# A change to a kernel

A Trainium2 kernel in raw Bass. Each change is traced through the code before it is run; then its result is given, and at the end why.

## The inputs

From the reference program:

~~~python
D_MODEL = 1024
BATCH = 1
SEQ = 256
DEPTH = 2
N_A = DEPTH // 2
N_B = DEPTH - N_A
D_FF = 2816
LRU_WIDTH = D_MODEL
LRU_BLOCKS = 4
LRU_BW = LRU_WIDTH // LRU_BLOCKS
CONV_W = 4
LRU_C = 8.0
N_HEADS = 16
HEAD_DIM = 64
D_ATTN = N_HEADS * HEAD_DIM
Q_BLOCK = 128
EPS = 1e-6
GRID_W = 64
CTX_LEN = 256
FOUR_GROUPS = 4
FOUR_GC = D_MODEL // 8
FOUR_WIDTH = FOUR_GROUPS * FOUR_GC
NA_HEADS = 8
NA_HEAD_DIM = D_MODEL // 16
NA_WIDTH = NA_HEADS * NA_HEAD_DIM
NA_WIN_ROWS = 8
NA_WIN_COLS = 16
POOL_SIZES = (2, 4, 8, 16)
POOL_GC = D_MODEL // len(POOL_SIZES)
MLP_HIDDEN = 4 * D_MODEL
N_MOD = 6
RMS_EPS = 1e-6
N_EVEN = (DEPTH + 1) // 2
N_ODD = DEPTH // 2
_drawn_inputs = setup_inputs
def setup_inputs(seed=0):
    out = dict(first_inputs(seed))
    for name, value in second_inputs(seed + 1).items():
        if name != "x":
            out[name + "_2"] = value
    return out
def setup_inputs(seed=0):
    import zlib
    import numpy as np
    out = dict(_drawn_inputs(seed))
    spreads = {}
    factors = {'ffn1_norm': 8.0,
     'mix_norm': 4.568,
     'a_b_r': 8.0,
     'a_b_i': 8.0,
     'kv_norm': 5.112,
     'k_norm': 8.0,
     'q_norm': 8.0,
     'ffn2_norm': 8.0,
     'norm1_g_2': 7.466,
     'norm2_g_2': 14.7,
     'q_norm_g_2': 24.853,
     'k_norm_g_2': 8.0,
     'rpb_2': 64.0,
     'pool_scale_2': 28.168}
    for name, (base, spread) in spreads.items():
        noise = np.random.default_rng([zlib.crc32(name.encode()), seed]).standard_normal(out[name].shape)
        drawn = base * np.exp(spread * noise) if base else spread * noise
        out[name] = __import__('jax').numpy.asarray(drawn.astype(out[name].dtype))
    for name, factor in factors.items():
        out[name] = (out[name] * factor).astype(out[name].dtype)
    return out
~~~

## The kernel

This version passes the check below. Parts that the changes do not touch are left out, as marked.

~~~python
from contextlib import ExitStack
import numpy as np
from concourse import bass, mybir
F32 = mybir.dt.float32
F32R = mybir.dt.float32r
ALU = mybir.AluOpType
ACT = mybir.ActivationFunctionType
AX_X = mybir.AxisListType.X
P = 128
D = 1024
T = 256
NC = D // P
# ... lines 13 to 17 left out
HD = 64
EPS = 1e-6
NMOD = 6
BIG = -1e30
UNIT = 1024
RING = 8
AHEAD = 6
LAG = 2
GROUPS = [(0, 0), (0, 1), (0, 4), (0, 5), (0, 2), (0, 3), (0, 6), (0, 7), (0, 8), (0, 9), (0, 10), (0, 11)]
# ... lines 27 to 50 left out
AT = {}
_n = 0
for _name, _count in PHASES:
    AT[_name] = _n
    _n += len(ORDER[_name]) if _name in ORDER else _count
UNITS = _n
# ... lines 57 to 78 left out
SMALL = ["ffn1_0", "ffn1_1", "mix_0", "mix_1", "kv", "ffn2_0", "ffn2_1", "n1_0", "n1_1", "n2_0", "n2_1",
         "cw0", "cw1", "cw2", "cw3", "cb", "br", "bi", "lam", "pscale"]
COL = {n: NC * i for i, n in enumerate(SMALL)}
COL["cond"] = NC * len(SMALL)
COL["bmod"] = COL["cond"] + 2 * NC
COL["kg"] = COL["bmod"] + 2 * NMOD * NC
COL["qg"], COL["qg2"], COL["kg2"] = COL["kg"] + 1, COL["kg"] + 2, COL["kg"] + 3
NSMALL = COL["kg"] + 4
CC = {"ident": 0, "ones": 128, "tri": 256, "headsum": 384, "stick": 512, "colmask": 896, "headbc": 960}
NCONST = CC["headbc"] + NC * P
NLATE = 1024 + 2 * P
# ... lines 90 to 96 stand in the diff
NORMS = "start ffn0 wout ffn1 ctx ffn2 wo ffn3 woe pool".split()
NRM = {n: i for i, n in enumerate(NORMS)}
NORM_BANK = {n: 0 for n in ("start", "wout", "ctx", "wo", "ffn3", "woe", "pool")}
PE_SUMS = ["ffn3"]
POOL_SUMS = {"ctx": 0}
# ... lines 102 to 110 stand in the diff
MOD_COL = 300
NA_PUMP = [AT["woe"] + _n for _n in (4, 5, 6, 7, 8, 9, 9, 10)]
GATE_UNITS = [AT["gates"] + _n for _n in (0, 1, 2, 4, 8, 9, 10, 11)]
R_UNITS = [AT["gates"] + _n for _n in (3, 6)]
I_UNITS = [AT["gates"] + _n for _n in (5, 7)]
STEPS = {"ffn0": 0, "ffn1": FFS, "ffn2": 2 * FFS, "ffn3": 3 * FFS, "mlp0": 4 * FFS, "mlp1": 4 * FFS + MLS}
class Signals:
    def __init__(self, sem):
# ... lines 119 to 129 left out
        self.unit_used = sem("unit_used")
        self.operand_hi = sem("operand_hi")
        self.operand_ready = sem("operand_ready")
        self.acc_ready = sem("acc_ready")
        self.acc_read = sem("acc_read")
# ... lines 135 to 139 left out
        self.ms_ready = sem("ms_ready")
# ... lines 141 to 170 left out
        self.mixed_in = sem("mixed_in")
        self.lru_tanh = sem("lru_tanh")
        self.lru_decay = sem("lru_decay")
        self.lru_m2 = sem("lru_m2")
        self.lru_sqrt = sem("lru_sqrt")
        self.lru_y = sem("lru_y")
        self.head_sq = sem("head_sq")
# ... lines 178 to 183 stand in the diff
        self.v_turned = sem("v_turned")
        self.v_out = sem("v_out")
        self.z_ready = sem("z_ready")
        self.z_masked = sem("z_masked")
        self.z_abs = sem("z_abs")
        self.e_ready = sem("e_ready")
        self.l_ready = sem("l_ready")
        self.sp_ready = sem("sp_ready")
        self.cum_ready = sem("cum_ready")
        self.w_arg = sem("w_arg")
        self.w_ready = sem("w_ready")
        self.o_ready = sem("o_ready")
# ... lines 196 to 211 left out
        self.tok_scale = sem("tok_scale")
# ... lines 213 to 226 left out
def build(nc, stream, x_in, ctx_in, small, consts, late, poolmat, tab, out):
    with ExitStack() as es:
# ... lines 229 to 231 left out
        w_hi = sb("w_hi", RING * UNIT, F32R)
        w_lo = sb("w_lo", RING * UNIT, F32R)
        x_t = sb("x", NC * T)
        u_hi_t = sb("u_hi", NC * 2 * T, F32R)
        u_lo_t = sb("u_lo", NC * 2 * T, F32R)
        hid_hi_t = sb("hid_hi", 2 * 512, F32R)
        hid_lo_t = sb("hid_lo", 2 * 512, F32R)
        rstd = sb("rstd", T)
# ... lines 240 to 244 left out
        buf = [sb(f"buf{n}", 2048) for n in range(5)]
        buf5 = sb("buf5", NC * (T + CONV - 1))
        psum = es.enter_context(nc.psum_tensor("psum", [P, 8, 512], F32))
        x = x_t[:, :].rearrange("p (k t) -> p k t", k=NC)
        u_hi = u_hi_t[:, :].rearrange("p (k t) -> p k t", k=NC)
        u_lo = u_lo_t[:, :].rearrange("p (k t) -> p k t", k=NC)
        u_hif = u_hi_t[:, :].bitcast(F32).rearrange("p (k t) -> p k t", k=NC)
# ... lines 252 to 263 left out
        ms, root_t = nrm[:, 0:512], nrm[:, 512:1024]
# ... lines 265 to 270 left out
        ident, ones, tri = (cst[:, CC[n]:CC[n] + P] for n in ("ident", "ones", "tri"))
# ... lines 272 to 275 left out
        def ck(t, k=NC):
            return t[:, :].rearrange("p (k t) -> p k t", k=k)
        def col(name, k=0, n=1):
            return prm[:, COL[name] + k:COL[name] + k + n]
        def ty(name, k=0, n=1):
            return tiny[:, TY[name] + k:TY[name] + k + n]
        def part(l, n, k=None, c=0):
            if k is None:
                return mod[:, l, NC * n:NC * (n + 1), c]
            return mod[:, l, NC * n + k, c:c + 1]
        def half(b):
            return slice(b * 512, (b + 1) * 512)
        def bank2(b):
            return psum[:, b, :].rearrange("p (k t) -> p k t", k=2)
        def over2(row):
            return row.unsqueeze(1).broadcast_to([P, 2, T])
        def sem(name):
            return es.enter_context(nc.semaphore(name))
        S = Signals(sem)
# ... lines 295 to 315 left out
        def _(pool):
            gp = nc.gpsimd
            def sum_squares(n):
                m = POOL_SUMS[NORMS[n]]
                for b in range(1, 4):
# ... lines 321 to 324 left out
                    gp.tensor_tensor(a, a, buf[4][:, half(b)], ALU.add).then_inc(S.pool_sum, 1)
                pool.wait_ge(S.pool_sum, 3 * m + 3)
                gp.tensor_tensor(buf[4][:, 0:T], buf[4][:, 0:T], buf[4][:, T:2 * T], ALU.add).then_inc(S.ctx_ssq, 1)
            pool.wait_ge(S.hi_ready, 4)
            pool.dma_start(cst[:, CC["tri"]:], consts[:, CC["tri"]:]).then_inc(S.mixer_consts_in, 16)
            for n, name in enumerate(NORMS):
                if name == "ctx":
                    pool.wait_ge(S.acc_ready, 4 * ACC["wout"] + 4)
                    pool.dma_start(buf[3][:, :], ctx_in).then_inc(S.ctx_in, 16)
                if name == "woe":
                    pool.wait_ge(S.acc_ready, 4 * ACC["ffn3"] + 4)
# ... lines 336 to 346 left out
        def _(act):
            sc = nc.scalar
            nxt = [0]
            def split_hi(c):
# ... lines 351 to 353 left out
                act.wait_ge(raw_landed[slot // 2], 16 * (c // RING + 1))
                before = [n for n in range(c - RING, -1, -RING) if n not in MOD_UNIT]
                if before:
                    act.wait_ge(S.unit_used, SPLIT[before[0]] + 1)
                u = slice(slot * UNIT, (slot + 1) * UNIT)
                sc.activation(w_hi[:, u], raw[:, u], ACT.Copy).then_inc(S.hi_ready, 1)
            def pump_to(last):
                while nxt[0] <= min(last, UNITS - 1):
                    split_hi(nxt[0])
                    nxt[0] += 1
            def x_updated(name, b):
# ... lines 365 to 367 left out
                else:
                    act.wait_ge(S.acc_read, 4 * RD[name] + b + 1)
            def square(n, src, b):
                if b == 0 and n:
                    act.wait_ge(S.ms_psum, n)
                sc.activation(buf[4][:, half(b)], src[:, half(b)], ACT.Square).then_inc(S.sq_ready, 1)
# ... lines 374 to 384 stand in the diff
                pump_to(early - 1)
                if norm and name in ROOTS:
                    root(name)
            def norm_only(name, early=0):
                for b in range(4):
                    x_updated(name, b)
                    square(NRM[name], x_t, b)
                pump_to(early - 1)
# ... lines 393 to 420 left out
            def mlp_hi(name, gain, b):
                x_updated(name, b)
                for k in (2 * b, 2 * b + 1):
                    sc.activation(u_hi[:, k, 0:T], x[:, k, :], ACT.Identity, scale=ty(gain, k)).then_inc(S.operand_hi, 1)
# ... lines 425 to 427 left out
            def sqrelu(name):
                c0, h0 = AT[name], STEPS[name]
                assert nxt[0] == c0 + AHEAD + 2
                last = min(end_of(name) + 4, UNITS)
# ... lines 432 to 450 left out
            def head_norm(name, t, pieces, w):
                for b in range(pieces):
                    act.wait_ge(S.acc_read, 4 * RD[name] + b + 1)
                    sc.activation(buf[4][:, half(b)], t[:, half(b)], ACT.Square).then_inc(S.head_sq, 1)
            def head_root(name, w):
                act.wait_ge(S.head_ms, HN[name] + 1)
                sc.activation(root_t[0:16, 0:w], ms[0:16, 0:w], ACT.Sqrt).then_inc(S.head_root, 1)
# ... lines 458 to 496 left out
            def r_tanh(n):
# ... lines 498 to 500 left out
                for k in (2 * n, 2 * n + 1):
                    sc.activation(tn[:, k, :], r[:, k, :], ACT.Tanh, bias=ty("sp4", k), scale=ty("sp4", k)).then_inc(S.lru_tanh, 1)
            def decay(n):
                act.wait_ge(S.lru_tanh, 2 * n + 2)
                for k in (2 * n, 2 * n + 1):
                    sc.activation(r[:, k, :], r[:, k, :], ACT.Exp, bias=ty("nsp4", k), scale=ty("nsp4", k)).then_inc(S.lru_decay, 1)
            def mult_root(b):
                act.wait_ge(S.lru_m2, b + 1)
                sc.activation(buf[4][:, half(b)], buf[4][:, half(b)], ACT.Sqrt).then_inc(S.lru_sqrt, 1)
            def gelu(b):
                act.wait_ge(S.acc_read, 4 * RD["gate"] + b + 1)
                sc.activation(buf[1][:, half(b)], buf[1][:, half(b)], ACT.Gelu_apprx_tanh).then_inc(S.gelu_done, 1)
# ... lines 513 to 554 left out
            gelu(2)
            gelu(3)
            pump_to(AT["wout"] + 3)
            pump_to(AT["wout"] + 5)
            y_hi(2)
            pump_to(AT["wout"] + 6)
            y_hi(3)
# ... lines 562 to 577 stand in the diff
            act.wait_ge(S.ms_ready, NRM["ctx"] + 1)
            sc.activation(root_t[:, T:2 * T], ms[:, T:2 * T], ACT.Sqrt).then_inc(S.root_ready, 1)
            swiglu("ffn2")
            gain_operand("mix_1", "ffn2", early=AT["q"] + AHEAD)
            pump_to(AT["q"] + 7)
            act.wait_ge(S.ms_psum, NRM["ffn2"] + 1)
            def q_square(b):
                act.wait_ge(S.acc_ready, 4 * ACC["q"] + b + 1)
                sc.activation(buf[4][:, (b % 2) * 512:(b % 2 + 1) * 512], psum[:, b, :], ACT.Square).then_inc(S.head_sq, 1)
            def q_head_root(name):
                act.wait_ge(S.head_ms, HN[name] + 1)
                sc.activation(q_root[0:16, :], q_ms[0:16, :], ACT.Sqrt).then_inc(S.head_root, 1)
# ... lines 590 to 594 left out
            act.wait_ge(S.head_sum, HN["qa"] + 1)
# ... lines 596 to 598 left out
            def decay_terms(g):
# ... lines 600 to 605 left out
                sc.activation(d, d, ACT.Exp, scale=-1.0).then_inc(S.e_ready, 1)
# ... lines 607 to 611 left out
            for g in range(NC):
# ... lines 613 to 619 left out
                sc.activation(u_hi[:, g, 0:T], psum[:, 5, T:2 * T], ACT.Copy).then_inc(S.operand_hi, 1)
# ... lines 621 to 626 left out
            act.wait_ge(S.ms_psum, NRM["ffn3"] + 1)
            for b in range(4):
                act.wait_ge(S.acc_read, 4 * RD["k2"] + b + 1)
                sc.activation(buf[4][:, half(b)], buf[1][:, half(b)], ACT.Square).then_inc(S.head_sq, 1)
# ... lines 631 to 633 left out
            act.wait_ge(S.head_sum, HN["k2"] + 1)
            for tt in range(2):
                act.wait_ge(S.acc_ready, 4 * ACC["fq2"] + tt + 1)
                sc.activation(buf[4][:, half(tt)], psum[:, tt, :], ACT.Copy).then_inc(S.f_out, 1)
# ... lines 638 to 677 left out
            def na_turn(i):
# ... lines 679 to 682 left out
                dst = pt[hh].rearrange("p (k q) -> p k q", k=4)[:, :, qt * P:(qt + 1) * P]
# ... lines 684 to 749 left out
        def _(dve):
# ... lines 751 to 753 left out
            def link(ins):
                chain[0] += 1
                ins.then_inc(S.dve_chain, 1)
                dve.wait_ge(S.dve_chain, chain[0])
# ... lines 758 to 773 left out
            def modulate(c, g, q):
# ... lines 775 to 789 left out
                first = macs[0]
                if ctx:
                    mac_done(accumulate(ctx_acc[n], w[0], 2 * q, 1))
                dve.wait_ge(S.mod_mac, first)
                ins = accumulate(acc, w[1], 2 * q + 1, 0)
                if ctx:
                    mac_done(ins)
                    dve.wait_ge(S.mod_mac, first + 1)
                    ins = accumulate(ctx_acc[n], w[1], 2 * q + 1, 1)
                ins.then_inc(S.lo_ready, 1)
            def pump_to(last):
                while nxt[0] <= min(last, UNITS - 1):
                    split_lo(nxt[0])
                    nxt[0] += 1
            def acc_ready(name, b):
                dve.wait_ge(S.acc_ready, 4 * ACC[name] + b + 1)
            def inverse(m, y):
                link(ve.reciprocal(y, m))
            def inverse_root(r, y):
                link(ve.tensor_tensor(y, r, y, ALU.mult))
                link(ve.scalar_tensor_tensor(r, r, -0.5, y, ALU.mult, ALU.mult))
                return ve.scalar_tensor_tensor(y, r, 1.5, y, ALU.add, ALU.mult)
            def rms(name):
                n = NRM[name]
                dve.wait_ge(S.ms_psum, n + 1)
                ve.tensor_scalar(ms[:, 0:T], psum[:, NORM_BANK.get(name, 7), 0:T], 1.0 / D, EPS, ALU.mult, ALU.add)\
                  .then_inc(S.ms_ready, 1)
                dve.wait_ge(S.ms_ready, n + 1)
# ... lines 818 to 820 left out
            def update_x(name, coef=None, banks=range(4)):
                for b in banks:
# ... lines 823 to 826 left out
                    else:
                        for k in (2 * b, 2 * b + 1):
                            ins = ve.scalar_tensor_tensor(x[:, k, :], bank2(b)[:, k % 2, :], coef(k), x[:, k, :],
                                                          ALU.mult, ALU.add)
                    ins.then_inc(S.acc_read, 1)
            def gain_operand_lo(op, gain, first=0, end=NC):
                for k in range(first, end):
                    dve.wait_ge(S.operand_hi, NC * OPS[op] + k + 1)
                    ve.scalar_tensor_tensor(u_lo[:, k, 0:T], x[:, k, :], col(gain, k), u_hif[:, k, 0:T],
                                            ALU.mult, ALU.subtract).then_inc(S.operand_ready, 1)
            def add_squares(name, b):
                dve.wait_ge(S.sq_ready, 4 * NRM[name] + b + 1)
                if b:
                    a = buf[4][:, half(0)]
# ... lines 841 to 847 stand in the diff
                        ve.scalar_tensor_tensor(x_t[:, half(b)], psum[:, b, :], coef, x_t[:, half(b)],
                                                ALU.mult, ALU.add).then_inc(S.acc_read, 1)
# ... lines 850 to 857 stand in the diff
                ve.tensor_tensor(u_lo[:, :, T:TS], part(l, 3).unsqueeze(2).broadcast_to([P, NC, 2]),
                                 u_hif[:, :, T:TS], ALU.subtract).then_inc(S.shift_lo, 1)
            def mlp_operand(op, gain, b):
                for k in (2 * b, 2 * b + 1):
                    dve.wait_ge(S.operand_hi, NC * OPS[op] + k + 1)
                    ve.scalar_tensor_tensor(u_lo[:, k, 0:T], x[:, k, :], ty(gain, k), u_hif[:, k, 0:T],
                                            ALU.mult, ALU.subtract).then_inc(S.operand_ready, 1)
            def normed_operand(op, gain, shift):
                v = ck(buf[3])
                for b in range(5):
# ... lines 868 to 871 left out
                    if b:
                        for k in (2 * b - 2, 2 * b - 1):
                            dve.wait_ge(S.operand_hi, NC * OPS[op] + k + 1)
                            ve.scalar_tensor_tensor(u_lo[:, k, 0:T], v[:, k, :], shift(k), u_hif[:, k, 0:T],
                                                    ALU.add, ALU.subtract).then_inc(S.operand_ready, 1)
            def decay_rates():
                dve.wait_ge(S.lam_exp, 1)
                e, den, q, q2, poly = (ty(n, n=NC) for n in ("e", "den", "q", "q2", "poly"))
# ... lines 880 to 888 left out
                ve.tensor_scalar(ty("sp4", n=NC), poly, 4.0, None, ALU.mult).then_inc(S.lam_ready, 1)
                ve.tensor_scalar(ty("nsp4", n=NC), poly, -4.0, None, ALU.mult).then_inc(S.lam_ready, 1)
# ... lines 891 to 916 left out
                    ve.scalar_tensor_tensor(cx[:, k, :], cx[:, k, :], ty("Gc", k), head_rs[:, T:2 * T],
                                            ALU.mult, ALU.mult).then_inc(S.ctx_full, 1)
# ... lines 919 to 922 left out
            def read_modulation(g, bank=6, at0=0):
                l, at = GROUPS[g][0], 4 * GROUPS[g][1]
# ... lines 925 to 928 left out
            def read_context_modulation(f):
                dve.wait_ge(S.ctx_summed, f + 1)
                for n, g in enumerate(CTX_GROUPS[f]):
                    at = 4 * GROUPS[g][1]
# ... lines 933 to 938 left out
            def scale_gain(dst, l, n, gain, c=0):
                link(ve.scalar_tensor_tensor(ty(dst, n=NC), part(l, n, c=c), 1.0, col(gain, n=NC), ALU.add, ALU.mult))
            def sqrelu(name):
                c0, h0 = AT[name], STEPS[name]
                assert nxt[0] == c0 + AHEAD + 2
                last = min(end_of(name) + 4, UNITS)
# ... lines 945 to 978 left out
            def head_norm(name, t, chunks, w, gain, b0, between=lambda: None):
                n = HN[name]
                dve.wait_ge(S.head_sum, n + 1)
                ve.tensor_scalar(ms[0:16, 0:w], psum[0:16, HEAD_BANK[name], 0:w], 1.0 / HD, EPS, ALU.mult, ALU.add)\
                  .then_inc(S.head_ms, 1)
                dve.wait_ge(S.head_ms, n + 1)
                inverse(ms[0:16, 0:w], head_rs[0:16, 0:w])
                dve.wait_ge(S.head_root, n + 1)
                inverse_root(root_t[0:16, 0:w], head_rs[0:16, 0:w]).then_inc(S.head_rs, 1)
                between()
                for b in range(chunks * w // 512):
                    dve.wait_ge(S.head_bc, HNP[name] + b + 1)
                    ve.scalar_tensor_tensor(t[:, half(b)], t[:, half(b)], col(gain), psum[:, b0 + b, :],
                                            ALU.mult, ALU.mult).then_inc(S.normed, 1)
# ... lines 993 to 997 left out
            ve.tensor_scalar(ty("brh", n=NC), col("br", n=NC), 0.5, None, ALU.mult).then_inc(S.lam_ready, 1)
            ve.tensor_scalar(ty("bih", n=NC), col("bi", n=NC), 0.5, None, ALU.mult).then_inc(S.lam_ready, 1)
# ... lines 1000 to 1043 left out
            def mult_square(b):
# ... lines 1045 to 1047 left out
                ve.scalar_tensor_tensor(buf[4][:, half(b)], buf[0][:, half(b)], 1.0, buf[4][:, half(b)],
                                        ALU.add, ALU.mult).then_inc(S.lru_m2, 1)
            def read_gate(b):
                acc_ready("gate", b)
                ve.tensor_tensor(ck(buf[1])[:, 2 * b:2 * b + 2, :], bank2(4 + b), over2(rstd[:, :]), ALU.mult)\
                  .then_inc(S.acc_read, 1)
# ... lines 1054 to 1064 left out
            def y_lo(b):
                dve.wait_ge(S.operand_hi, NC * OPS["y"] + 2 * b + 2)
                ve.tensor_tensor(u_lo[:, 2 * b:2 * b + 2, 0:T], ck(buf[1])[:, 2 * b:2 * b + 2, :],
                                 u_hif[:, 2 * b:2 * b + 2, 0:T], ALU.subtract).then_inc(S.operand_ready, 2)
# ... lines 1069 to 1095 left out
            y_lo(2)
            pump_to(AT["wout"] + 5)
            y_full(3)
            pump_to(AT["wout"] + 6)
            y_lo(3)
            pump_to(AT["ffn1"] + AHEAD - 1)
            update_and_operand("wout", "ffn1", "ffn2_0", 1.0)
# ... lines 1103 to 1131 stand in the diff
              .then_inc(S.ms_ready, 1)
            rc = head_rs[:, T:2 * T]
            dve.wait_ge(S.ms_ready, NRM["ctx"] + 1)
            inverse(ms[:, T:2 * T], rc)
            dve.wait_ge(S.root_ready, ROOTS["ctx"] + 1)
            link(inverse_root(root_t[:, T:2 * T], rc))
            swiglu("ffn2")
            update_and_operand("ffn2", "mix1", "mix_1", 0.5)
            pump_to(AT["q"] + AHEAD - 1)
            dve.wait_ge(S.ms_psum, NRM["ffn2"] + 1)
            ve.tensor_scalar(eps_ms, psum[:, 7, 0:T], EPS / D, EPS * EPS, ALU.mult, ALU.add).then_inc(S.ms_ready, 1)
            pump_to(AT["q"] + 7)
            def q_mean(name):
                dve.wait_ge(S.head_sum, HN[name] + 1)
                dve.wait_ge(S.ms_ready, NRM["ffn2"] + 1)
                ve.scalar_tensor_tensor(q_ms[0:16, :], psum[0:16, HEAD_BANK[name], 0:T], 1.0 / HD, eps_ms[0:16, :],
                                        ALU.mult, ALU.add).then_inc(S.head_ms, 1)
            def q_scale(name):
                dve.wait_ge(S.head_ms, HN[name] + 1)
                inverse(q_ms[0:16, :], head_rs[0:16, 0:T])
                dve.wait_ge(S.head_root, HN[name] + 1)
                inverse_root(q_root[0:16, :], head_rs[0:16, 0:T]).then_inc(S.head_rs, 1)
            def q_normed(name, b, spread):
                dve.wait_ge(S.head_bc, HNP[name] + b % 2 + 1)
                ve.scalar_tensor_tensor(buf[0][:, half(b)], buf[0][:, half(b)], col("qg"), psum[:, spread, :],
                                        ALU.mult, ALU.mult).then_inc(S.normed, 1)
            def q_read(b):
                dve.wait_ge(S.head_sq, HNP["qa"] + b + 1)
# ... lines 1160 to 1180 left out
            def softplus(g):
                dve.wait_ge(S.l_ready, g + 1)
                d = sp_slots[g % 3]
                ve.scalar_tensor_tensor(d, z_slots[g % 4], 0.0, d, ALU.max, ALU.add).then_inc(S.sp_ready, 1)
            def weight_argument(g):
# ... lines 1186 to 1188 left out
                ve.tensor_tensor(z[:, :, T:STICK], z[:, :, T:STICK], bank2(5)[:, 0, :].rearrange("p (h c) -> p h c", h=2),
                                 ALU.subtract).then_inc(S.w_arg, 1)
# ... lines 1191 to 1222 left out
            link(ve.tensor_tensor(ty("Gp", n=NC), part(1, 2), col("pscale", n=NC), ALU.mult))
# ... lines 1224 to 1262 left out
            def na_scores(i):
# ... lines 1264 to 1269 left out
                at = (h % 4) * 6 * HD + (2 - 2 * qt) * HD
# ... lines 1271 to 1279 left out
                ve.tensor_scalar(s, s, ty("na", a + 3), None, ALU.mult).then_inc(S.na_p, 1)
# ... lines 1281 to 1316 left out
            tok, tok_scale = ty("tok", n=8), ty("tok_scale", n=2)
# ... lines 1318 to 1333 left out
                    ins = ve.scalar_tensor_tensor(v, bank2(4 + g)[:, kk, :], ty("H1", 2 * g + kk), v, ALU.mult, ALU.add)
                ins.then_inc(S.pooled_full, 1)
            def pooled_lo(g):
                dve.wait_ge(S.pooled_hi, g + 1)
                ve.tensor_tensor(u_lo[:, 2 * g:2 * g + 2, 0:T], ck(buf[1])[:, 2 * g:2 * g + 2, :], u_hif[:, 2 * g:2 * g + 2, 0:T],
                                 ALU.subtract).then_inc(S.pooled_lo, 1)
# ... lines 1340 to 1364 left out
        def _(pe):
            te = nc.tensor
            def unit_ready(c, i=0):
                pe.wait_ge(S.lo_ready, RING * i + c + 1)
            def operand(name, k):
                pe.wait_ge(S.operand_ready, NC * OPS[name] + k + 1)
            def read(name, b):
                pe.wait_ge(S.acc_read, 4 * RD[name] + b + 1)
            def norm_sum(name):
                n = NRM[name]
                if name in PE_SUMS:
                    for k in range(NC):
                        pe.wait_ge(S.sq_ready, 4 * n + k // 2 + 1)
                        ins = te.matmul(psum[:, NORM_BANK.get(name, 7), 0:T], ones, buf[4][:, k * T:(k + 1) * T], start=k == 0,
                                        stop=k == NC - 1)
                    ins.then_inc(S.ms_psum, 1)
                    return
                if name in POOL_SUMS:
                    pe.wait_ge(S.ctx_ssq, 1)
                else:
                    pe.wait_ge(S.ssq_ready, DVE_SUMS[name] + 1)
                if n == 0:
                    pe.wait_ge(S.consts_in, 16)
                if name == "ctx":
                    pe.wait_ge(S.v_out, 1)
                te.matmul(psum[:, NORM_BANK.get(name, 7), 0:T], ones, buf[4][:, 0:T], start=True, stop=True)\
                  .then_inc(S.ms_psum, 1)
            def product(dst, c, at, hi, lo, first, last, begins=None):
                w = slice((c % RING) * UNIT + at, (c % RING) * UNIT + at + P)
                ins = te.matmul(dst, w_hi[:, w], hi, start=first, stop=False, skip_group_check=True)
                done = int(begun[0] != c) if begins is None else begins
                if done:
                    ins.then_inc(S.unit_used, done)
                    begun[0] = c
                te.matmul(dst, w_hi[:, w], lo, start=False, stop=False, skip_group_check=True)
                return te.matmul(dst, w_lo[:, w], hi, start=False, stop=last, skip_group_check=True)
            begun = [-1]
            def all_k(c, i, dst, w=T):
# ... lines 1403 to 1419 left out
            def one_k(c, i, hi, lo, b0, first, last, free=None):
                unit_ready(c, i)
                for n in range(NC):
# ... lines 1423 to 1425 left out
                    if last and n % 2:
                        ins.then_inc(S.acc_ready, 1)
                return ins
            def project(name, op, b0, free=None, hooks={}, first=0, end=NC, unit0=None):
                for k in range(first, end):
                    operand(op, k)
                    one_k((AT[name] if unit0 is None else unit0) + k - first, 0, u_hi[:, k, 0:T], u_lo[:, k, 0:T], b0, k == 0, k == NC - 1,
                          free if k == 0 else None)
                    if k in hooks:
                        hooks[k]()
# ... lines 1436 to 1467 left out
            def swiglu(name, norm):
# ... lines 1469 to 1472 left out
                first = [bank2(UP_BANK[j])[:, n, :] for j in range(2) for n in range(2)]
# ... lines 1474 to 1479 left out
                for j in range(2, 10):
                    up(unit_at(name, "up", j), 0, j, UP_BANK[j], h0)
                    if j == 2:
                        pe.wait_ge(S.ms_ready, NRM[norm] + 1)
# ... lines 1484 to 1498 left out
            def sqrelu(name, norm, between=None):
# ... lines 1500 to 1524 left out
                pe.wait_ge(S.ms_ready, NRM[norm] + 1)
                down(0, first=True)
                down(1)
                for j in range(3, MLS):
                    up_pair(j)
                    down(j - 1)
                    if j in SUM_AT[name]:
                        g = HOME[name][SUM_AT[name].index(j)]
                        pe.wait_ge(S.up_scaled, h0 + j + 1)
                        sum_modulation(g, MOD_ACC[g], last_unit(g), bank=4 + 2 * (j % 2), at=MOD_COL)
                down(MLS - 1, last=True)
# ... lines 1536 to 1542 stand in the diff
                    ins = te.matmul(psum[0:16, b, 0:w], headsum[:, first + m, :], sq[:, m * w:(m + 1) * w],
                                    start=m == 0, stop=m == chunks - 1)
                ins.then_inc(S.head_sum, 1)
            def head_spread(name, chunks, w, b0, free=lambda b: None, first=0):
                pe.wait_ge(S.head_rs, HN[name] + 1)
                per = 512 // w
                for m in range(chunks):
                    b = b0 + m // per
                    if m % per == 0:
                        free(m // per)
                    ins = te.matmul(psum[:, b, (m % per) * w:(m % per + 1) * w], headbc[:, first + m, :], head_rs[0:16, 0:w],
                                    start=m % per == 0, stop=True, skip_group_check=True)
                    if m % per == per - 1:
                        ins.then_inc(S.head_bc, 1)
            swiglu("ffn0", "start")
            project("rec", "mix0", 0, lambda b: read("ffn0", b), hooks={1: lambda: norm_sum("ffn0")})
            pe.wait_ge(S.ms_ready, NRM["ffn0"] + 1)
            pe.wait_ge(S.ctx_read, 1)
            def gate_chunk(k, done):
                unit_ready(GATE_UNITS[k])
                for n in range(NC):
                    ins = product(bank2(4 + n // 2)[:, n % 2, :], GATE_UNITS[k], n * P, u_hi[:, k, 0:T], u_lo[:, k, 0:T],
                                  k == 0 and n % 2 == 0, k == NC - 1, begins=done * (n == 0))
                    if k == NC - 1 and n % 2:
                        ins.then_inc(S.acc_ready, 1)
# ... lines 1568 to 1588 left out
            unit_ready(GATE_UNITS[7])
            for n in range(NC):
                for k in (6, 7):
                    ins = product(bank2(4 + n // 2)[:, n % 2, :], GATE_UNITS[k], n * P, u_hi[:, k, 0:T], u_lo[:, k, 0:T],
                                  False, k == NC - 1, begins=int(n == (0 if k == 6 else NC - 1)))
                if n % 2:
                    ins.then_inc(S.acc_ready, 1)
            begun[0] = GATE_UNITS[NC - 1]
# ... lines 1597 to 1619 stand in the diff
            norm_sum("ffn2")
            for m in range(4, NC):
                unit_ready(AT["q"] + m)
                for k in range(NC):
                    ins = product(qb[m], AT["q"] + m, k * P, u_hi[:, k, 0:T], u_lo[:, k, 0:T], k == 0 and m % 2 == 0,
                                  k == NC - 1)
                if m % 2:
                    ins.then_inc(S.acc_ready, 1)
                if m == 4:
                    head_sums("qa", buf[4], 4, T, lambda: None)
            qt_, kt_ = ck(buf[0]), ck(buf[1])
            head_spread("qa", 4, T, 6, lambda b: pe.wait_ge(S.ms_ready, NRM["ffn2"] + 1))
            head_sums("qb", buf[4], 4, T, lambda: pe.wait_ge(S.head_ms, HN["qa"] + 1), 4)
            def scores(g):
                pe.wait_ge(S.normed, HNP["qa" if g < 4 else "qb"] + 2)
# ... lines 1635 to 1644 left out
            def sums_after(g):
                pe.wait_ge(S.sp_ready, g + 1)
                if g == 0:
                    pe.wait_ge(S.head_ms, HN["qb"] + 1)
# ... lines 1649 to 1653 left out
                te.matmul(psum[:, 5, 0:T].rearrange("p (h c) -> p h c", h=2), tri, s[:, :, T:STICK], start=True, stop=True,
                          skip_group_check=True).then_inc(S.cum_ready, 1)
# ... lines 1656 to 1664 left out
            def out_products(k, blocks):
                c = AT["wo"] + k
                unit_ready(c)
                for n in blocks:
                    ins = product(bank2(n // 2)[:, n % 2, :], c, n * P, u_hi[:, k, 0:T], u_lo[:, k, 0:T],
                                  k == 0 and n % 2 == 0, k == NC - 1)
                    if k == NC - 1 and n % 2:
                        ins.then_inc(S.acc_ready, 1)
# ... lines 1673 to 1675 left out
            for g in range(NC):
# ... lines 1677 to 1681 left out
                if g:
                    if g == 1:
                        pe.wait_ge(S.normed, HNP["qb"] + 2)
# ... lines 1685 to 1692 left out
            for n in range(4):
# ... lines 1694 to 1697 left out
                for k in range(NC):
                    at = ((AT["k2"] + k // 2) % RING) * UNIT + ((k % 2) * 4 + n) * P
                    w, dst = slice(at, at + P), psum[:, 4 + n, T:2 * T]
                    te.matmul(dst, w_hi[:, w], u_hi[:, k, T:2 * T], start=k == 0, stop=False, skip_group_check=True)
                    te.matmul(dst, w_hi[:, w], u_lo[:, k, T:2 * T], start=False, stop=False, skip_group_check=True)
                    te.matmul(dst, w_lo[:, w], u_hi[:, k, T:2 * T], start=False, stop=False, skip_group_check=True)
                if n == 0:
                    norm_sum("ffn3")
            for k in range(NC):
                operand("even", k)
                for n in range(4):
                    ins = product(psum[:, 4 + n, 0:T], AT["k2"] + k // 2, ((k % 2) * 4 + n) * P, u_hi[:, k, 0:T],
# ... lines 1710 to 1723 stand in the diff
                    pe.wait_ge(S.late_in, 16)
                    pe.wait_ge(S.f_out, 2)
                    pe.wait_ge(S.normed, HNP["k2"] + 4)
                if g >= 2:
                    pe.wait_ge(S.dft1_out, g - 1)
                for qt in range(2):
                    at = qt * 512
                    ins = te.matmul(psum[:, 4 + g % 2, :], buf[4][:, at + g * P:at + (g + 1) * P],
                                    buf5[:, at:at + 512], start=qt == 0, stop=qt == 1)
# ... lines 1733 to 1741 left out
            def group_product(g):
# ... lines 1743 to 1745 left out
                else:
                    pe.wait_ge(S.head_ms, HN["q2"] + 1)
# ... lines 1748 to 1751 left out
            q2, k2 = ck(buf[0])[:, 4:8, :], ck(buf[1], 4)
            def na_scores(p):
                m, qt = p // 2, p % 2
                if p == 0:
                    pe.wait_ge(S.normed, HNP["q2"] + 2)
# ... lines 1757 to 1763 left out
            pe.wait_ge(S.ms_ready, NRM["ffn3"] + 1)
            for k in range(NC):
# ... lines 1766 to 1768 left out
                for tt in range(2):
                    ins = token_product(psum[:, tt, :], c, (k % 2) * 512, k, tt, k == 0, k == NC - 1)
                    if k == NC - 1:
                        ins.then_inc(S.acc_ready, 1)
                if k == 3:
                    head_sums("k2", buf[4], 4, 512, lambda: read("k2", 3))
            for k in range(NC):
# ... lines 1776 to 1778 left out
                for n in range(4):
                    ins = product(bank2(2 + n // 2)[:, n % 2, :], c, ((k % 2) * 4 + n) * P, u_hi[:, k, 0:T], u_lo[:, k, 0:T],
                                  k == 0 and n % 2 == 0, k == NC - 1)
                    if k == NC - 1 and n % 2:
                        ins.then_inc(S.acc_ready, 1)
# ... lines 1784 to 1869 left out
            for b in range(4):
                read("mlp0", b)
                for qt in range(2):
                    for kk in range(2):
                        at = (2 * (b % 2) + kk) * P
# ... lines 1875 to 1877 left out
            def pool_tokens(g):
# ... lines 1879 to 1882 left out
                for kk in range(2):
                    for qt in range(2):
                        tok = buf[3][:, qt * 1024 + (2 * g + kk) * P:qt * 1024 + (2 * g + kk + 1) * P]
# ... lines 1886 to 1961 left out
def shape_constants():
# ... lines 1963 to 1968 left out
        for half in range(2):
# ... lines 1970 to 1978 left out
    cst[:, CC["colmask"]:CC["colmask"] + HD] = np.tile(np.where(window, 0.0, BIG), (2, 1))
# ... lines 1980 to 1995 left out
def bias_windows(rpb):
# ... lines 1997 to 1999 left out
    for c in range(64):
        at = 64 + 15 - c
# ... lines 2002 to 2023 left out
~~~

## The check

Each version is built for the chip and then run in the instruction-level simulator with its race detector on. The run must end, and the outputs must be finite and agree with the reference within bounds. A version can fail by a data race, a semaphore race, a deadlock, NaN or inf, wrong values, a read of memory that it has not written, or a refusal by the build. The simulator fills memory that was never written with NaN and refuses most reads of bytes that still belong to an earlier tile. The race detector takes semaphore waits and drains, with what follows from them, as order. Queue order serves between TensorE's matmuls and transposes, except in the row-tile case below; on another engine it does not order a compute instruction's write after an earlier compute instruction's read, whatever the distance. It also counts as data races, when nothing orders them, two engines on one PSUM bank and 32-partition quadrant, reads included; two matmuls from different row tiles of one tiling mode into one bank and quadrant; and two Pool instructions in which different Q7 cores both read or both write the same 16 partitions, the cores being counted from each operand's start partition. A wait on an engine's compute instruction covers its earlier compute instructions. Most reads of SBUF or PSUM bytes last written under another tensor's name are refused, padding included.

## Change 1, to the kernel above

~~~diff
--- before.py
+++ after.py
@@ -90,7 +90,8 @@
 STICK = T + P
 TABW = 4 * 6 * HD
 TY = {n: NC * i for i, n in enumerate(["cond", "cond2", "negabs", "e", "den", "q", "q2", "poly", "sp4", "nsp4", "relu",
-                                       "G1", "Gc", "G2", "H1", "H2", "Gp", "s", "na", "na_rest", "tok", "tok_scale", "s_third", "brh", "bih"])}
+                                       "G1", "Gc", "G2", "H1", "H2", "Gp", "s", "na", "na_rest", "tok", "tok_scale", "s_third", "brh", "bih", "kcol", "kh", "kh1", "kh2", "kh3",
+                                       "ky", "ky1", "ky2", "ky3"])}
 OPS = {n: i for i, n in enumerate("ffn0 mix0 y ffn1 kv ffn2 mix1 att ffn3 even mixed mlp0 mlp1".split())}
 ACC = {n: i for i, n in enumerate("ffn0 rec gate wout ffn1 k v ffn2 q wo ffn3 k2 fq2 v2 woe mlp0 pool mlp1".split())}
 RD = {n: i for i, n in enumerate("ffn0 rec gate wout ffn1 k v ffn2 wo ffn3 k2 fq2 v2 woe mlp0 pool mlp1".split())}
@@ -102,9 +103,10 @@
 DVE_SUMS = {n: i for i, n in enumerate(n for n in NORMS if n not in PE_SUMS and n not in POOL_SUMS)}
 ROOTS = {n: i for i, n in enumerate(n for n in NORMS if n != "ffn2")}
 TS = T + 2
-HN = {"k": 0, "qa": 1, "qb": 2, "k2": 3, "q2": 4}
-HNP = {"k": 0, "qa": 4, "qb": 6, "k2": 8, "q2": 12}
-HEAD_BANK = {"k": 0, "qa": 4, "qb": 4, "q2": 7, "k2": 4}
+HN = {"qa": 0, "qb": 1, "k2": 2, "q2": 3}
+HNP = {"qa": 0, "qb": 2, "k2": 4, "q2": 8}
+HEAD_BANK = {"qa": 4, "qb": 4, "q2": 7, "k2": 4}
+KCOL = 300
 CTX_FROM = 10
 ATT_PUMP = [AT["wo"] + 4, AT["wo"] + 6] + [AT["ffn3"] + _g for _g in range(6)]
 UP_BANK = [4, 5, 7] + [4 + _j % 2 for _j in range(3, FFS)]
@@ -178,6 +180,15 @@
         self.head_sum = sem("head_sum")
         self.head_ms = sem("head_ms")
         self.head_root = sem("head_root")
+        self.kv_scale = sem("kv_scale")
+        self.k_cols = sem("k_cols")
+        self.k_cols_read = sem("k_cols_read")
+        self.k_sq = sem("k_sq")
+        self.k_sum = sem("k_sum")
+        self.k_ms = sem("k_ms")
+        self.k_root = sem("k_root")
+        self.k_turned = sem("k_turned")
+        self.k_out = sem("k_out")
         self.head_rs = sem("head_rs")
         self.head_bc = sem("head_bc")
         self.normed = sem("normed")
@@ -374,11 +385,11 @@
             def root(name):
                 act.wait_ge(S.ms_ready, NRM[name] + 1)
                 sc.activation(root_t[:, 0:T], ms[:, 0:T], ACT.Sqrt).then_inc(S.root_ready, 1)
-            def gain_operand(gain, name, norm=True, early=0):
+            def gain_operand(gain, name, norm=True, early=0, t0=0):
                 for b in range(4):
                     x_updated(name, b)
                     for k in (2 * b, 2 * b + 1):
-                        sc.activation(u_hi[:, k, 0:T], x[:, k, :], ACT.Identity, scale=col(gain, k))\
+                        sc.activation(u_hi[:, k, t0:t0 + T], x[:, k, :], ACT.Identity, scale=col(gain, k))\
                           .then_inc(S.operand_hi, 1)
                     if norm:
                         square(NRM[name], x_t, b)
@@ -562,16 +573,22 @@
             pump_to(AT["ffn1"] + AHEAD - 1)
             gain_operand("ffn2_0", "wout", early=AT["ffn1"] + 8)
             swiglu("ffn1")
-            gain_operand("kv", "ffn1", early=AT["k"] + AHEAD)
+            gain_operand("kv", "ffn1", early=AT["k"] + AHEAD, t0=T)
+            gain_operand("ffn1_1", "ffn1", norm=False)
             pump_to(AT["v"] + 4)
             act.wait_ge(S.ms_psum, NRM["ffn1"] + 1)
-            head_norm("k", buf[1], 4, T)
-            head_root("k", T)
+            for b in range(4):
+                act.wait_ge(S.acc_ready, 4 * ACC["k"] + b + 1)
+                sc.activation(buf[4][:, half(b)], psum[:, b, :], ACT.Square).then_inc(S.k_sq, 1)
+            act.wait_ge(S.k_ms, 2)
+            sc.activation(ty("na", n=32), ty("kh", n=32), ACT.Sqrt).then_inc(S.k_root, 1)
+            pump_to(AT["v"] + 6)
+            for b in range(4):
+                act.wait_ge(S.k_turned, b + 1)
+                sc.activation(buf[1][:, half(b)], psum[:, b, :], ACT.Identity, scale=col("kg")).then_inc(S.k_out, 1)
             pump_to(AT["ffn2"] + AHEAD - 1)
-            act.wait_ge(S.acc_ready, 4 * ACC["v"] + 4)
-            gain_operand("ffn1_1", "ffn1", norm=False)
             act.wait_ge(S.ctx_in, 16)
-            act.wait_ge(S.head_sum, HN["k"] + 1)
+            act.wait_ge(S.k_sum, 4)
             for b in range(4):
                 square(NRM["ctx"], buf[3], b)
             pump_to(AT["ffn2"] + 7)
@@ -841,7 +858,7 @@
                     link(ve.tensor_tensor(a, a, buf[4][:, half(b)], ALU.add))
                 if b == 3:
                     ve.tensor_tensor(buf[4][:, 0:T], buf[4][:, 0:T], buf[4][:, T:2 * T], ALU.add).then_inc(S.ssq_ready, 1)
-            def update_and_operand(name, op, gain, coef):
+            def update_and_operand(name, op, gain, coef, t0=0):
                 for b in range(5):
                     if b < 4:
                         acc_ready(name, b)
@@ -850,8 +867,9 @@
                     if b:
                         for k in (2 * b - 2, 2 * b - 1):
                             dve.wait_ge(S.operand_hi, NC * OPS[op] + k + 1)
-                            ve.scalar_tensor_tensor(u_lo[:, k, 0:T], x[:, k, :], col(gain, k), u_hif[:, k, 0:T],
-                                                    ALU.mult, ALU.subtract).then_inc(S.operand_ready, 1)
+                            ve.scalar_tensor_tensor(u_lo[:, k, t0:t0 + T], x[:, k, :], col(gain, k),
+                                                    u_hif[:, k, t0:t0 + T], ALU.mult, ALU.subtract)\
+                              .then_inc(S.operand_ready, 1)
                         add_squares(name, b - 1)
             def shift_operand(l):
                 dve.wait_ge(S.shift_hi, l + 1)
@@ -1103,29 +1121,42 @@
             pump_to(AT["ffn1"] + 7)
             rms("wout")
             swiglu("ffn1")
-            update_and_operand("ffn1", "kv", "kv", 0.5)
+            update_and_operand("ffn1", "kv", "kv", 0.5, T)
             read_context_modulation(1)
             modulation_done("ffn1")
             dve.wait_ge(S.ctx_read, 2)
             pump_to(AT["k"] + AHEAD - 1)
             rms("ffn1")
-            for dst, n, gain, c in (("G1", 1, "n1_0", 0), ("Gc", 1, "n1_0", 1)):
-                scale_gain(dst, 0, n, gain, c)
+            scale_gain("G1", 0, 1, "n1_0", 0)
+            ve.scalar_tensor_tensor(ty("Gc", n=NC), part(0, 1, c=1), 1.0, col("n1_0", n=NC), ALU.add, ALU.mult)\
+              .then_inc(S.kv_scale, 1)
+            gain_operand_lo("ffn2", "ffn1_1")
+            pump_to(AT["v"] + 2)
+            dve.wait_ge(S.k_cols, 1)
+            k_cols = psum[:, 7, KCOL:KCOL + 8].rearrange("p (m t) -> p m t", t=2)[:, :, 0]
+            ve.tensor_copy(ty("kcol", 0, 2), k_cols[:, 0:2])
+            ve.tensor_scalar(ty("kcol", 2, 2), k_cols[:, 2:4], EPS, None, ALU.mult).then_inc(S.k_cols_read, 1)
             pump_to(AT["v"] + 4)
+            def by_heads(t):
+                return t.rearrange("p (h c) -> p h c", c=HD)
             for b in range(4):
-                acc_ready("k", b)
-                ve.tensor_tensor(ck(buf[1])[:, 2 * b:2 * b + 2, :], bank2(b), over2(rstd[:, :]), ALU.mult)\
-                  .then_inc(S.acc_read, 1)
-            head_norm("k", buf[1], NC, T, "kg", 0)
+                dve.wait_ge(S.k_sq, b + 1)
+                ve.tensor_reduce(ty("kh", 8 * b, 8), by_heads(buf[4][:, half(b)]), mybir.AxisListType.X, ALU.add).then_inc(S.k_sum, 1)
+            dve.wait_ge(S.k_sum, 4)
+            for tt in range(2):
+                h = ty("kh", 16 * tt, 16)
+                ve.tensor_scalar(h, h, 1.0 / HD, ty("kcol", 2 + tt), ALU.mult, ALU.add).then_inc(S.k_ms, 1)
+            dve.wait_ge(S.k_ms, 2)
+            inverse(ty("kh", n=32), ty("ky", n=32))
+            dve.wait_ge(S.k_root, 1)
+            link(inverse_root(ty("na", n=32), ty("ky", n=32)))
+            for b in range(4):
+                ve.tensor_tensor(by_heads(buf[0][:, half(b)]), by_heads(psum[:, b, :]),
+                                 ty("ky", 8 * b, 8).unsqueeze(2).broadcast_to([P, 8, HD]), ALU.mult).then_inc(S.acc_read, 1)
             pump_to(AT["ffn2"] + AHEAD - 1)
             for b in range(4):
                 acc_ready("v", b)
-                ve.tensor_tensor(ck(buf[0])[:, 2 * b:2 * b + 2, :], bank2(4 + b), over2(rstd[:, :]), ALU.mult)\
-                  .then_inc(S.acc_read, 1)
-            gain_operand_lo("ffn2", "ffn1_1")
-            for b in range(4):
-                dve.wait_ge(S.v_turned, b + 1)
-                ve.tensor_copy(buf[2][:, half(b)], psum[:, b, :]).then_inc(S.v_out, 1)
+                ve.tensor_scalar(buf[2][:, half(b)], psum[:, 4 + b, :], ty("kcol", b // 2), None, ALU.mult).then_inc(S.acc_read, 1)
             pump_to(AT["ffn2"] + 7)
             dve.wait_ge(S.ms_psum, NRM["ctx"] + 1)
             ve.tensor_scalar(ms[:, T:2 * T], psum[:, NORM_BANK["ctx"], 0:T], 1.0 / D, EPS, ALU.mult, ALU.add)\
@@ -1536,7 +1567,7 @@
             def head_sums(name, sq, chunks, w, free, first=0):
                 b = HEAD_BANK[name]
                 free()
-                if name == "k":
+                if name == "qa":
                     pe.wait_ge(S.mixer_consts_in, 16)
                 for m in range(chunks):
                     pe.wait_ge(S.head_sq, HNP[name] + (m * w) // 512 + 1)
@@ -1597,23 +1628,46 @@
             pe.wait_ge(S.i_read, NC)
             project("wout", "y", 0)
             swiglu("ffn1", "wout")
-            def k_sums():
-                head_sums("k", buf[4], NC, T, lambda: read("k", 0))
-            def k_spread():
-                head_spread("k", NC, T, 0, lambda b: read("k", b))
-            project("k", "kv", 0, lambda b: read("ffn1", b), hooks={2: lambda: norm_sum("ffn1")})
-            pe.wait_ge(S.ms_ready, NRM["ffn1"] + 1)
+            def token_product(dst, c, at, k, tt, first, last, t0=0):
+                w, t = slice((c % RING) * UNIT + at, (c % RING) * UNIT + at + 512), slice(t0 + tt * P, t0 + (tt + 1) * P)
+                ins = te.matmul(dst, u_hi[:, k, t], w_hi[:, w], start=first, stop=False)
+                if begun[0] != c:
+                    ins.then_inc(S.unit_used, 1)
+                    begun[0] = c
+                te.matmul(dst, u_hi[:, k, t], w_lo[:, w], start=False, stop=False)
+                return te.matmul(dst, u_lo[:, k, t], w_hi[:, w], start=False, stop=last)
+            def project_tokens(name, b0, free, hooks):
+                for k in range(NC):
+                    operand("kv", k)
+                    unit_ready(AT[name] + k)
+                    for b in range(4):
+                        if k == 0:
+                            free(b)
+                        ins = token_product(psum[:, b0 + b, :], AT[name] + k, (b % 2) * 512, k, b // 2, k == 0, k == NC - 1, T)
+                        if k == NC - 1:
+                            ins.then_inc(S.acc_ready, 1)
+                    if k in hooks:
+                        hooks[k]()
+            def scale_columns():
+                pe.wait_ge(S.kv_scale, 1)
+                for m, src in enumerate((rstd[:, 0:P], rstd[:, P:T], ms[:, 0:P], ms[:, P:T])):
+                    ins = te.matmul(psum[:, 7, KCOL + 2 * m:KCOL + 2 * m + 2], src, ident[:, 0:2], start=m == 0, stop=True,
+                                    skip_group_check=True)
+                ins.then_inc(S.k_cols, 1)
+            def turn_keys():
+                for b in range(4):
+                    read("k", 2 if b < 2 else 3)
+                    for m in range(4):
+                        chunk, tt = 2 * b + m // 2, m % 2
+                        ins = te.transpose(psum[:, b, m * P:(m + 1) * P], buf[0][:, tt * D + chunk * P:tt * D + (chunk + 1) * P],
+                                           ident)
+                    ins.then_inc(S.k_turned, 1)
+            project_tokens("k", 0, lambda b: read("ffn1", b), {2: lambda: norm_sum("ffn1"), 5: scale_columns})
+            pe.wait_ge(S.k_cols_read, 1)
             pe.wait_ge(S.ctx_read, 2)
-            project("v", "kv", 4, hooks={1: k_sums, 3: k_spread})
-            v_raw = ck(buf[0])
-            for b in range(4):
-                pe.wait_ge(S.normed, HNP["k"] + b + 1)
-                for m in range(4):
-                    chunk = 4 * (b % 2) + m
-                    read("v", chunk // 2)
-                    ins = te.transpose(psum[:, b, m * P:(m + 1) * P], v_raw[:, chunk, (b // 2) * P:(b // 2 + 1) * P],
-                                       ident)
-                ins.then_inc(S.v_turned, 1)
+            project_tokens("v", 4, lambda b: None, {4: turn_keys})
+            pe.wait_ge(S.k_out, 4)
+            read("v", 3)
             swiglu("ffn2", "ctx")
             qb = [bank2(m // 2)[:, m % 2, :] for m in range(NC)]
             by_chunk(AT["q"], "mix1", qb[:4], S.acc_ready)
@@ -1710,14 +1764,6 @@
                                   u_lo[:, k, 0:T], False, k == NC - 1)
                     if k == NC - 1:
                         ins.then_inc(S.acc_ready, 1)
-            def token_product(dst, c, at, k, tt, first, last):
-                w, t = slice((c % RING) * UNIT + at, (c % RING) * UNIT + at + 512), slice(tt * P, (tt + 1) * P)
-                ins = te.matmul(dst, u_hi[:, k, t], w_hi[:, w], start=first, stop=False)
-                if begun[0] != c:
-                    ins.then_inc(S.unit_used, 1)
-                    begun[0] = c
-                te.matmul(dst, u_hi[:, k, t], w_lo[:, w], start=False, stop=False)
-                return te.matmul(dst, u_lo[:, k, t], w_hi[:, w], start=False, stop=last)
             dftc = buf5[:, 1024:1024 + 2 * P]
             def token_dft(g):
                 if g == 0:
~~~

### Trace

1. Hunks in order.
- `TY` gains kcol, kh..kh3 and ky..ky3, eight columns each.
- `HN`, `HNP` and `HEAD_BANK` lose "k"; `KCOL = 300` is new.
- Nine semaphores are added; `kv_scale`, `k_cols`, `k_cols_read`, `k_sq`, `k_sum`, `k_ms`, `k_root`, `k_turned` and `k_out`.
- ACT: `gain_operand` takes `t0`; kv goes to u_hi T:2T; ffn1_1 moves earlier; K is squared from banks 0-3 into buf[4], rooted into `na`, and copied out turned into buf[1].
- DVE: `update_and_operand` takes `t0`; kcol is copied from bank 7; per-head sums and scales follow; scaled K goes to buf[0], V from banks 4-7 straight to buf[2]. The loop with `v_turned` and `v_out` goes.
- PE: the `mixer_consts_in` wait moves to "qa"; token-major K (banks 0-3) and V (banks 4-7), `scale_columns` in bank 7, `turn_keys` in banks 0-3. `token_product` moves up with a `t0`.

2. Tables. `ty("kh", n=32)` covers kh, kh1, kh2, kh3; `ty("ky", n=32)` likewise. `ty("na", n=32)` covers na, na_rest, tok, tok_scale, which are adjacent. "qa" becomes 0 and its first `head_sq` count 1. With the K squares moved to `k_sq`, the first `head_sq` increment is that of `q_square(0)`. qa 0-1, qb 2-3, k2 4-7, q2 from 8: the counts are consistent. The size of `tiny` is in a line left out.

3. Does the kv operand overwrite something live? ACT writes u_hi T:2T after `x_updated("ffn1", b)`, and PE reads T:2T with t0=T in both projections. The ffn1_1 operand at 0:T follows all ffn1 updates, hence the last ffn1 products. `OPS` has kv then ffn2, and ACT issues kv then ffn1_1, so DVE's waits at `NC * OPS["ffn2"] + k + 1` match. Earlier users of T:2T are in unseen lines.

4. `scale_columns`, at k=5 of project k. It waits `kv_scale` 1, which DVE posts after `rms("ffn1")`. That needs `ms_psum` from the hook at k=2, and the root that ACT issues after `pump_to(AT["k"] + 5)`. PE reaches unit k+5 with that pump, so no circle arises here. Four matmuls write bank 7 columns 300-307; m=0 starts and clears the bits, the rest overwrite. Since every partition of `rstd` holds the same row, column 0 is rstd by token. DVE reads kcol 0,1 and EPS*ms into 2,3. V into bank 7 waits `k_cols_read` 1, which also covers the copy before it. Closed.

5. Arithmetic of K. Normalising raw*rstd with EPS equals raw/sqrt(mean(raw^2) + EPS/rstd^2), and 1/rstd^2 is ms. `inverse(ms, rstd)` leaves ms intact, so kcol 2,3 carry the right term. Bank b holds token half b//2 and features (b%2)*512; kh columns 8b..8b+7 follow, and tt=1 takes 16..31. The maths holds.

6. Races on the K path. ACT squares bank b after `acc_ready`; DVE waits `k_sq`, reduces buf[4], posts `k_sum`, then waits `k_sum` 4 before reading kh, which also covers kcol. `k_ms` 2 precedes both ACT's Sqrt and the reciprocal; `k_root` 1 precedes `inverse_root`, whose last write is linked. ACT squares the context into buf[4] only after `k_sum` 4. Nothing open.

7. `turn_keys`, at k=4 of project v. For b=0: chunks 0,1, both token halves, so buf[0] halves 0 and 2; `read("k", 2)` covers three. For b=3: chunks 6,7, halves 1 and 3; `read("k", 3)` covers four. Banks 0-3 have been read by then for the same reason. ACT waits `k_turned` b+1 and writes buf[1]; PE then waits `k_out` 4 and `read("v", 3)`. DVE's `pump_to(AT["v"] + 4)` comes before the K scaling and PE needs unit v+4 before the hook: satisfied. Layout in bank b is chunk 2b+m//2, token half m%2, the chunk-major form that buf[1] had.

8. The removed DVE block held
`dve.wait_ge(S.v_turned, b + 1)` and
`ve.tensor_copy(buf[2][:, half(b)], psum[:, b, :]).then_inc(S.v_out, 1)`.
Who waited on these? `v_turned` was awaited by that block only in the printed lines. `v_out` is awaited in PE's `norm_sum`:
`if name == "ctx": pe.wait_ge(S.v_out, 1)`,
in front of the ctx matmul into `NORM_BANK["ctx"]`, bank 0. No hunk changes that function. Is it replaced by another increment? The new V read posts `acc_read`, and the K exit on ACT posts `k_out`; neither touches `v_out`. No printed line of the new version increments it. The semaphore stays 0.

9. Is that wait reached? `swiglu("ffn2", "ctx")` passes norm "ctx" to PE; DVE has `dve.wait_ge(S.ms_psum, NRM["ctx"] + 1)` right after `pump_to(AT["ffn2"] + 7)`, and norms are counted in order, so the ctx sum must be issued on PE. The call inside swiglu is in a left-out line, but `ms_psum` cannot reach that count otherwise. PE stands at `v_out >= 1`; DVE stands at `ms_psum`; ACT stands at `ms_ready` for ctx before its Sqrt. An increment from a later phase could not help, since every engine's later work is behind these waits.

10. Remaining places. The moved `mixer_consts_in` wait precedes headsum's first use, "qa"; `ident` is used by the K code but lies in the first part of consts, before "tri", awaited with `consts_in`. `token_product` is the same form of F32R product that fq2 used. Transposes of F32 into F32 banks were there before for V. No refusal shows.

11. Weighing. The K and V rewrite traces clean up to its end. The certain fault is the orphaned `v_out` wait: it is met on every schedule at the ctx norm, before any output. A hidden increment of `v_out` before that point is the only escape, and its name and removed producer make it unlikely. Forecast: the run, or the build, ends in a deadlock.

Verdict before the run: it deadlocks (chance of passing: 4 in 100).

### Result

The version deadlocked.

~~~text
DeadlockException: Deadlock detected!
simulate(): machine quiescent with 48 timeline(s) still parked — deadlock:
  core 0 I-1071: parked on SemWait { wait: SyncWait { sync_type: semaphore, id: 121, ant_name: Some("ms_ready"), wait_mode: sem_ge_imm, wait_value: Some(5), wait_reg: None }, receive_overhead_ns: 8 }
  core 0 I-124: parked on SemWait { wait: SyncWait { sync_type: semaphore, id: 114, ant_name: Some("acc_ready"), wait_mode: sem_ge_imm, wait_value: Some(44), wait_reg: None }, receive_overhead_ns: 8 }
  core 0 I-16645: parked on SemWait { wait: SyncWait { sync_type: semaphore, id: 110, ant_name: Some("lo_ready"), wait_mode: sem_ge_reg, wait_value: None, wait_reg: Some("SP_tmp_66") }, receive_overhead_ns: 0 }
  core 0 I-3970: parked on SemWait { wait: SyncWait { sync_type: semaphore, id: 120, ant_name: Some("ms_psum"), wait_mode: sem_ge_imm, wait_value: Some(5), wait_reg: None }, receive_overhead_ns: 7 }
[cut]
~~~

## Trying a fix

Steps 8 and 9 found it. The wait on `ms_ready` for 5 is ACT's for norm "ctx" (`NRM` 4), and the one on `ms_psum` for 5 is DVE's. Both sit behind PE's `v_out` wait, absent from the cut message. Bank 0's last reader is now ACT, posting `k_out`.

~~~diff
--- before.py
+++ after.py
@@ -1418,5 +1418,5 @@
                     pe.wait_ge(S.consts_in, 16)
                 if name == "ctx":
-                    pe.wait_ge(S.v_out, 1)
+                    pe.wait_ge(S.k_out, 1)
                 te.matmul(psum[:, NORM_BANK.get(name, 7), 0:T], ones, buf[4][:, 0:T], start=True, stop=True)\
                   .then_inc(S.ms_psum, 1)
~~~

`k_out` 1 follows ACT's read of bank 0, which the ctx matmul overwrites, and PE has already waited for `k_out` 4 before `swiglu("ffn2", "ctx")`, so the new wait cannot block. The count is right for the first bank. What remains is a second fault behind the deadlock: a left-out wait on `v_out`, or an error in the K and V layouts or scales, whose values have not been compared yet. The traced K and V steps make this unlikely. Chance of passing: 88 in 100.

The patched version passed the check.

The patched version passed in the simulator and was not run on a chip. This confirms that PE's wait was the block, and that neither risk in the forecast shows there. The patch cures the fault. It adds no order, because `pe.wait_ge(S.k_out, 4)` already precedes `swiglu("ffn2", "ctx")`, and it gives up nothing of the change. The declarations of `v_turned` and `v_out` remain, with no printed use.

## Why change 1 failed

The rule comes from the code: a wait needs an increment that can still happen. In the kernel before the change, DVE's copy out of bank 0 posted `v_out`, and this kept the ctx sum off that bank until it had been read.

A chip would hang too: the Trainium skill, in Debugging Trainium Hangs, names unsatisfiable semaphore waits as a usual cause of kernel hangs.

The trace in hindsight. The forecast before the run was right. Step 8 decided it, by listing the waits that hung on the removed block, and step 9 followed it to the stalled engines.

Step 9 placed the ctx sum inside `swiglu`, which is in left-out lines, and inferred it from `ms_psum`. Steps 2 and 3 left the size of `tiny` and the earlier users of u_hi T:2T to unseen lines. The deadlock alone could not settle whether the K and V rewrite gives right values. The pass of the patched version supports steps 3 to 7 in the simulator.

To carry over. When a rewrite removes a block that increments a semaphore, search every engine's code, helpers with a branch on a phase name included, for waits on that semaphore, and check that the increments which do not depend on that wait still reach its count. Where they do not, give the wait another producer, or drop it if other waits already give the order.
